# A change to a kernel

A Trainium2 kernel in Tile. Each change is traced through the code before it is run; then its result is given, and at the end why.

## The inputs

From the reference program:

~~~python
D_MODEL = 1024
BATCH = 1
SEQ = 1024
DEPTH = 2
N_A_LAYERS = DEPTH // 2
N_B_LAYERS = DEPTH - N_A_LAYERS
CONV_WIDTH = 31
FOX_HEADS = 16
FOX_HEAD_DIM = D_MODEL // FOX_HEADS
MEM_LEN = 256
MEM_HEADS = 4
MEM_HEAD_DIM = D_MODEL // MEM_HEADS
D_FF = 4 * D_MODEL
Q_BLOCK = 128
RMS_EPS = 1e-6
LN_EPS = 1e-5
kernel_name = "yoco_conformer_fox_hybrid"
_drawn_inputs = setup_inputs
def setup_inputs(seed: int = 0) -> dict:
    key = jax.random.key(seed)
    ks = iter(jax.random.split(key, 40))
    def nrm(shape, scale):
        return jax.random.normal(next(ks), shape, jnp.float32) * scale
    def gain(shape):
        return 1.0 + nrm(shape, 0.05)
    D = D_MODEL
    return {
        "x": nrm((BATCH, SEQ, D), 1.0),
        "mem": nrm((BATCH, MEM_LEN, D), 1.0),
        "norm_mix_g": gain((DEPTH, D)),
        "norm_mem_g": gain((DEPTH, D)),
        "norm_memsrc_g": gain((DEPTH, D)),
        "norm_ff_g": gain((DEPTH, D)),
        "mem_wq": nrm((DEPTH, D, D), D ** -0.5),
        "mem_wk": nrm((DEPTH, D, D), D ** -0.5),
        "mem_wv": nrm((DEPTH, D, D), D ** -0.5),
        "mem_wo": nrm((DEPTH, D, D), 0.5 * D ** -0.5),
        "ff_w1": nrm((DEPTH, D, D_FF), D ** -0.5),
        "ff_w2": nrm((DEPTH, D_FF, D), 0.5 * D_FF ** -0.5),
        "conv_pw1_w": nrm((N_A_LAYERS, D, 2 * D), D ** -0.5),
        "conv_pw1_b": nrm((N_A_LAYERS, 2 * D), 0.02),
        "conv_dw_w": nrm((N_A_LAYERS, CONV_WIDTH, D), CONV_WIDTH ** -0.5),
        "conv_dw_b": nrm((N_A_LAYERS, D), 0.02),
        "conv_ln_g": gain((N_A_LAYERS, D)),
        "conv_ln_b": nrm((N_A_LAYERS, D), 0.02),
        "conv_pw2_w": nrm((N_A_LAYERS, D, D), 0.5 * D ** -0.5),
        "conv_pw2_b": nrm((N_A_LAYERS, D), 0.02),
        "kv_norm_g": gain((D,)),
        "kvf_w": nrm((D, 2 * D + FOX_HEADS), D ** -0.5),
        "fgate_b": 3.0 + nrm((FOX_HEADS,), 0.5),
        "fox_wq": nrm((N_B_LAYERS, D, D), D ** -0.5),
        "fox_wo": nrm((N_B_LAYERS, D, D), 0.5 * D ** -0.5),
        "final_norm_g": gain((D,)),
    }
def setup_inputs(seed=0):
    import zlib
    import numpy as np
    out = dict(_drawn_inputs(seed))
    spreads = {}
    factors = {'norm_mix_g': 3.057,
     'norm_mem_g': 8.0,
     'norm_memsrc_g': 8.0,
     'conv_pw1_b': 7.631,
     'conv_dw_b': 4.435,
     'conv_ln_g': 3.036,
     'conv_ln_b': 8.0,
     'kv_norm_g': 6.351}
    for name, (base, spread) in spreads.items():
        noise = np.random.default_rng([zlib.crc32(name.encode()), seed]).standard_normal(out[name].shape)
        drawn = base * np.exp(spread * noise) if base else spread * noise
        out[name] = __import__('jax').numpy.asarray(drawn.astype(out[name].dtype))
    for name, factor in factors.items():
        out[name] = (out[name] * factor).astype(out[name].dtype)
    return out
~~~

## The kernel

This version passes the check below. Parts that the changes do not touch are left out, as marked.

~~~python
import math
from contextlib import ExitStack, contextmanager
from functools import partial
from collections import defaultdict
from itertools import chain
import concourse.bass as bass
import concourse.tile as tile
from concourse import mybir
from concourse._compat import with_exitstack
from concourse.masks import make_causal_mask, make_identity
F32 = mybir.dt.float32
F32R = mybir.dt.float32r
AF = mybir.ActivationFunctionType
ALU = mybir.AluOpType
AX = mybir.AxisListType
PSUM = bass.MemoryType.PSUM
P = 128
D = 1024
S = 1024
NCH = D // P
HALF = 512
MEM = 256
MEM_HEADS = 4
FF = 4096
FFC = 1024
HEADS = 16
HD = 64
TAPS = 31
PAD = TAPS - 1
SMALL_FIRST = 4000
# ... lines 31 to 42 stand in the diff
COLS = {}
_n = 0
for _name, _w in (
    ("mix0", 8), ("mix1", 8), ("mem0", 8), ("mem1", 8), ("src0", 8), ("src1", 8),
    ("ff0", 8), ("ff1", 8), ("kv", 8), ("final", 8),
    ("pw1_b", 16), ("dw_b", 8), ("ln_g", 8), ("ln_b", 8), ("pw2_b", 8), ("dw_w", 8 * TAPS),
):
    COLS[_name] = _n
    _n += _w
NCOLS = _n
class Halves:
    def __init__(self, pool):
        self.tiles = [
            [pool.tile([P, HALF], F32, name=f"x{c}{t}") for t in range(2)] for c in range(NCH)
        ]
    def __getitem__(self, index):
        _, c, sl = index
        t = sl.start // HALF
        return self.tiles[c][t][:, sl.start - t * HALF : sl.stop - t * HALF]
@with_exitstack
def trunk(ctx, tc, a, out):
    nc = tc.nc
    act, dve, pool, pe = nc.scalar, nc.vector, nc.gpsimd, nc.tensor
    const = ctx.enter_context(tc.tile_pool(name="const", bufs=1))
    wp = ctx.enter_context(tc.tile_pool(name="w", bufs=2))
    dram = ctx.enter_context(tc.tile_pool(name="dram", bufs=1, space=bass.MemoryType.DRAM))
# ... lines 69 to 81 left out
    def in_order():
        traced = nc.cur_bb.bb.instructions
        last = traced[-1]
        yield
        start = next(k for k in reversed(range(len(traced))) if traced[k] is last) + 1
        before = {}
        for i in traced[start:]:
            if i.engine in before:
                tc.add_manual_dep(
                    i, before[i.engine],
                    mybir.DependencyInfo(mybir.DependencyClass.NoSync, mybir.DependencyReason.DATA),
                    reason="in order",
                )
            before[i.engine] = i.name
    xpool = ExitStack()
# ... lines 97 to 99 left out
    def load_x(x, src, sl):
        for c in range(NCH):
            nc.sync.dma_start(x[:, c, sl], src[:, c, sl])
    X = open_x()
    hpool = None
    nrm = ctx.enter_context(tc.tile_pool(name="nrm", bufs=2))
    shift(nrm)
    ps = ctx.enter_context(tc.tile_pool(name="ps", bufs=2, space=PSUM))
    def bank(p):
        return p.tile([P, HALF], F32, name="mm", tag="mm")
    def banks(n):
        return tc.tile_pool(name="pm", bufs=n, space=PSUM)
    def split(hi, lo, src, sub=None):
        act.copy(hi, src)
        (sub or dve).tensor_tensor(lo, src, hi.bitcast(F32), op=ALU.subtract)
    def token_mean(acc):
        m = bank(ps)[:, : acc.shape[-1] // P]
# ... lines 117 to 119 left out
    def spread(v):
        nb = v.shape[-1]
        r = bank(ps)
        with tc.high_priority(offset=SMALL_FIRST):
# ... lines 124 to 129 left out
    def sum_of_squares(chunks):
        n = chunks[0].shape[-1]
        acc = nrm.tile([P, HALF], F32, name="acc", tag="t", bufs=4)[:, :n]
        for c, ch in enumerate(chunks):
            if c == 0:
                act.activation(acc, ch, AF.Square)
            else:
                sq = nrm.tile([P, HALF], F32, name="t", tag="t", bufs=4)[:, :n]
                act.activation(sq, ch, AF.Square)
                dve.tensor_tensor(acc, acc, sq, op=ALU.add)
        return acc
    def inverse_rms(chunks, eps):
        acc = sum_of_squares(chunks)
        with tc.high_priority(offset=SMALL_FIRST):
            return rms_of_sums(acc, eps)
    def rms_of_sums(acc, eps):
        m = token_mean(acc)
        nb = m.shape[-1]
        v = nrm.tile([P, 4], F32, name="v")[:, :nb]
        dve.tensor_scalar(v, m, eps, None, op0=ALU.add)
        r = nrm.tile([P, 4], F32, name="r")[:, :nb]
        pool.tensor_tensor(r, v, mhalf[:, :nb], op=ALU.pow)
        return r
    def by_coming(sl):
        return [X[:, c, sl] for c in ((0, 1, 4, 5, 2, 3, 6, 7) if sl.start == 0 else (0, 1, 4, 5, 6, 7, 2, 3))]
    def rmsnorm_split(tiles, chunks, gain=None, coming=None):
        rb = spread(inverse_rms(coming or chunks, RMS_EPS))
        n = chunks[0].shape[-1]
        for c, ch in enumerate(chunks):
            t = nrm.tile([P, HALF], F32, name="h", tag="t", bufs=4)[:, :n]
            if gain:
                dve.scalar_tensor_tensor(t, ch, col(gain, c), rb, op0=ALU.mult, op1=ALU.mult)
            else:
                dve.tensor_tensor(t, ch, rb, op=ALU.mult)
            split(*tiles[c], t)
    @contextmanager
    def operand_pool():
        nonlocal hpool
        with tc.tile_pool(name="h", bufs=1, reuse_waits="tile") as hpool:
# ... lines 169 to 171 left out
    def normalize(hs, gain, sl):
        rmsnorm_split(
            [[y[:, sl] for y in h] for h in hs], [X[:, c, sl] for c in range(NCH)], gain, by_coming(sl)
        )
    def normalized(gain=None):
        hs = operands()
        for sl in HALVES:
            normalize(hs, gain, sl)
        return hs
    def weights(src, gain=None):
        n = src.shape[-1]
        raw = wp.tile([P, NCH, P], F32, name="raw", tag="raw", bufs=2)[:, :, :n]
        nc.sync.dma_start(raw, src)
# ... lines 185 to 187 left out
        wh = wp.tile([P, NCH, P], F32R, name="wh", tag="wh")[:, :, :n]
        wl = wp.tile([P, NCH, P], F32R, name="wl", tag="wl")[:, :, :n]
        split(wh, wl, raw)
        return wh, wl
    def passes(a, b):
        return ((a[0], b[0]),) if len(a) == 1 else ((a[1], b[0]), (a[0], b[1]), (a[0], b[0]))
    def product(out_ps, terms):
        terms = [p for t in terms for p in passes(*t)]
        for i, (x, y) in enumerate(terms):
            pe.matmul(out_ps, x, y, start=i == 0, stop=i == len(terms) - 1)
# ... lines 198 to 201 left out
    def linear(pm, get, n, hs, evac, sls=HALVES):
        for m in range(n):
            w = get(m)
            for sl in sls:
                t = bank(pm)
                product(t, by_weights(w, hs, sl))
                evac(m, sl, t)
    def linear_by_halves(pm, get, n, hs, evac):
        for sl in HALVES:
            linear(pm, get, n, hs, evac, (sl,))
    def add_to_x(m, sl, t):
        dve.tensor_tensor(X[:, m, sl], t, X[:, m, sl], op=ALU.add)
    def conv_layer(pm, prep):
        with tc.tile_pool(name="conv", bufs=2) as cp:
            for sl in HALVES:
                next(prep)
                load_x(X, a["xT"], sl)
# ... lines 219 to 223 left out
            def layer_norm(s, acc):
                nm = nrm.tile([P, 4], F32, name="nm")
# ... lines 226 to 228 left out
                C = [X[:, m, HALVES[s]] for m in range(NCH)]
                for c in C:
                    dve.tensor_tensor(c, c, nmb, op=ALU.add)
                rb = spread(inverse_rms(C, LN_EPS))
                for m, c in enumerate(C):
                    dve.tensor_tensor(c, c, rb, op=ALU.mult)
                    act.activation(c, c, AF.Silu, bias=col("ln_b", m), scale=col("ln_g", m))
                    split(*(y.rearrange("p (n s) -> p s n", s=2)[:, s, :] for y in ss[m]), c)
            def add_x(m, sl, t):
                x = nrm.tile([P, HALF], F32, name="x", tag="t", bufs=4)
                nc.sync.dma_start(x, a["xT"][:, m, sl])
                dve.scalar_tensor_tensor(
                    X[:, m, sl], t, col("pw2_b", m), x, op0=ALU.add, op1=ALU.add
# ... lines 242 to 273 left out
    def gated_unit(pm, cp, m, ws, hs, u, sl):
        sg = cp.tile([P, HALF], F32, name="sg")
        for j, w in zip((1, 0), ws):
# ... lines 277 to 280 left out
            else:
                dve.scalar_tensor_tensor(
                    u[:, :, sl.start // 2 : sl.stop // 2],
                    t.rearrange("p (n s) -> p s n", s=2), col("pw1_b", m),
                    sg.rearrange("p (n s) -> p s n", s=2), op0=ALU.add, op1=ALU.mult,
                )
    def tap_sums(cp):
        n = TAPS // 2
        w = par[:, COLS["dw_w"] : COLS["dw_w"] + NCH * TAPS].rearrange("p (m t) -> p m t", m=NCH)
        sums = cp.tile([P, NCH, n + 1], F32, name="sums", bufs=1)
        dve.tensor_copy(sums[:, :, n : n + 1], w[:, :, 2 * n :])
        two = w[:, :, : 2 * n].rearrange("p m (t s) -> p m t s", s=2)
        dve.tensor_tensor(sums[:, :, :n], two[:, :, :, 0], two[:, :, :, 1], op=ALU.add)
        return sums
    def convolve(cp, m, u, sums):
# ... lines 296 to 299 left out
        dve.tensor_tensor(d0, even[:, : n + k], odd[:, : n + k], op=ALU.subtract)
        dve.tensor_tensor(d1, even[:, 1 : n + k], odd[:, : n + k - 1], op=ALU.subtract)
        both = cp.tile([P, n], F32, name="both")
        dve.tensor_scalar(
            both, odd[:, :n], sums[:, 0:1], col("dw_b", m), op0=ALU.mult, op1=ALU.add
        )
        for j in range(1, k + 1):
            dve.scalar_tensor_tensor(
                both, odd[:, j : j + n], sums[:, j : j + 1], both, op0=ALU.mult, op1=ALU.add
            )
        out = [X[:, m, sl] for sl in HALVES]
        for s, d, taps in ((0, d0, k + 1), (1, d1, k)):
            y = both
            for j in range(taps):
                w = col("dw_w", m * TAPS + 2 * j + s)
                dve.scalar_tensor_tensor(
                    out[s], d[:, j : j + n], w, y, op0=ALU.mult, op1=ALU.add
                )
                y = out[s]
    mats = [
        (
            dram.tile([P, NCH, D], F32, name=f"mqk{layer}"),
            dram.tile([NCH, P, NCH, P], F32, name=f"mvo{layer}"),
        )
        for layer in range(2)
# ... lines 325 to 327 left out
    def prep_pools(n):
        with tc.tile_pool(name="prep", bufs=2) as pp, tc.tile_pool(name="pps", bufs=n, space=PSUM) as pq:
            yield pp, pq
    def memory_matrices(pp, pq, layer):
        wq, wk, wv, wo = (a[f"mem_{n}{layer}"] for n in ("wq", "wk", "wv", "wo"))
        ad, vd = mats[layer]
        def get(src):
            raw = pp.tile([P, NCH, P], F32, name="praw", bufs=3)
            nc.sync.dma_start(raw, src)
            return raw
        mem = pp.tile([P, NCH, MEM], F32, name="mem", bufs=1)
        nc.sync.dma_start(mem, a["memT"])
        if layer == 0:
            r = inverse_rms([mem[:, c, :] for c in range(NCH)], RMS_EPS)
# ... lines 342 to 344 left out
        for c in range(NCH):
            act.activation(mem[:, c, :], mem[:, c, :], AF.Copy, scale=col(f"src{layer}", c))
        for h in range(MEM_HEADS):
            kv = []
            for w, n in ((wk, "kt"), (wv, "vt")):
                t = bank(pq).rearrange("p (c m) -> p c m", c=2)
                for c in range(2):
                    x = get(w[2 * h + c])
                    product(t[:, c, :], [((x[:, k, :],), (mem[:, k, :],)) for k in range(NCH)])
                o = pp.tile([P, 2, MEM], F32, name=n, bufs=1)
                if w is wk:
                    if layer == h == 0:
                        dve.tensor_copy(rt, r)
                        dve.tensor_copy(rs, spread(r))
                    rb = mem_r[1].unsqueeze(1).to_broadcast([P, 2, MEM])
                    with tc.high_priority(offset=SMALL_FIRST):
                        dve.tensor_tensor(o, t, rb, op=ALU.mult)
                else:
                    act.copy(o, t)
# ... lines 364 to 366 left out
            for j in range(2):
                x = get(wq[h, j])
                for g in range(2):
                    t = bank(pq).rearrange("p (f m) -> p f m", f=2)
                    o = pp.tile([P, 4, P], F32, name="o").rearrange("p (f b) n -> p f (b n)", f=2)
                    for f in range(2):
# ... lines 373 to 375 left out
                        gain = col(f"mem{layer}", 4 * j + 2 * g + f)
# ... lines 377 to 381 left out
            for j in range(2):
                x = get(wo[h, j])
                for mc in range(2):
                    t = bank(pq)
# ... lines 386 to 401 left out
    def mem_attention(layer):
        ad, vd = mats[layer]
        with (
            operand_pool(),
            banks(4) as pm,
            tc.tile_pool(name="mps", bufs=2, space=PSUM) as pq,
            tc.tile_pool(name="mp", bufs=1) as pp,
            tc.tile_pool(name="mt", bufs=2) as tp,
        ):
            A = operands()
            for c in range(NCH):
                raw = wp.tile([P, NCH, P], F32, name="raw", tag="raw", bufs=2)
                nc.sync.dma_start(raw.rearrange("p k n -> p (k n)"), ad[:, c, :])
                split(*A[c], raw.rearrange("p k n -> p (k n)"))
            def scores(xs, sc, blk):
                scale = sc[:, blk : blk + 1]
                for g in range(2):
                    s = bank(pm)
                    product(s, [
                        (
                            [x[:, blk * P : (blk + 1) * P] for x in xs[k]],
                            [y[:, g * HALF : (g + 1) * HALF] for y in A[k]],
# ... lines 424 to 426 left out
                    p = tp.tile([P, HALF], F32, name="p", bufs=3)
                    mx = tp.tile([P, 2], F32, name="mx")
                    dve.reduce_max(mx, s.rearrange("p (h m) -> p h m", h=2), axis=AX.X)
# ... lines 430 to 442 left out
            def transposed(pt, blk, g, p):
                t = bank(pq)
                for i in range(4):
                    pe.transpose(t[:, i * P : (i + 1) * P], p[:, i * P : (i + 1) * P], ident)
                split(
# ... lines 448 to 450 left out
            late = None
            for sl in HALVES:
                sc = tp.tile([P, 16], F32, name="sc")[:, :4]
                r = inverse_rms([X[:, c, sl] for c in range(NCH)], RMS_EPS)
                dve.tensor_scalar(sc, r, 1.0 / math.sqrt(D // MEM_HEADS), None, op0=ALU.mult)
                pt = [pp.tile([P, NCH, HALF], F32R, name=f"pt{x}") for x in "hl"]
                probs = [[x[:, k, :] for x in pt] for k in range(NCH)]
                xs = [[pp.tile([P, HALF], F32R, name=f"xs{x}{c}") for x in "hl"] for c in range(NCH)]
                for c in range(NCH):
                    split(*xs[c], X[:, c, sl])
                for blk in range(4):
                    for g, p in scores(xs, sc, blk):
                        if late:
                            transposed(*late)
                        late = pt, blk, g, p
                early = [(weights(vd[m]), bank(pm)) for m in range(2)]
                half = HALF // 2
                for w, t in early:
                    product(t[:, :half], by_weights(w, probs, slice(0, half)))
                transposed(*late)
                late = None
                for m in range(NCH):
                    w, t = early[m] if m < len(early) else (weights(vd[m]), bank(pq))
                    rest = slice(half if m < len(early) else 0, HALF)
                    product(t[:, rest], by_weights(w, probs, rest))
                    add_to_x(m, sl, t)
    def mlp(layer, copy=None):
# ... lines 478 to 489 stand in the diff
            tc.tile_pool(name="ops", bufs=14, reuse_waits="tile") as op,
            tc.tile_pool(name="mw", bufs=2, reuse_waits="tile") as pw,
            banks(6) as pm,
        ):
# ... lines 494 to 499 stand in the diff
                else:
                    src = w2[(g - UP) // 4, g % 4 + 4 * j]
                r = pw.tile([P, NCH, P], F32, name=f"r{j}")
                nc.sync.dma_start(r, src)
                for i in range(2):
                    raws[g, f"b{i + 1}{j + 1}"] = r[:, 4 * i : 4 * i + 4, :]
            def combine(g, name):
                x, y = {"t1": ("b12", "b11"), "t2": ("b22", "t1"), "t3": ("b22", "b12"), "t4": ("b21", "t2")}[name]
# ... lines 508 to 518 stand in the diff
                    (g, b, x, (g, c), pm)
                    for b, x, c in (("b11", "a11", "c11"), ("b21", "a12", "c11"), ("b12", "a11", "c12"), ("b22", "a12", "c12"))
                ]
            for g in (1, 0):
                for b, x, c in (("b11", "a21", "c21"), ("b12", "a21", "c22"), ("b21", "a22", "c21"), ("b22", "a22", "c22")):
                    if g:
                        again[len(steps)] = {"b11": 4, "b21": 5, "b12": 6, "b22": 7}[b]
                    steps.append((g, b, x, (g, c), pm if g else ps))
# ... lines 527 to 534 stand in the diff
                before[n].append(partial(f, *args))
            def at_end(n, f, *args):
                after[n].append(partial(f, *args))
# ... lines 538 to 549 stand in the diff
                for out, x1, op_, x2 in (
                    (z, y, ALU.add, z), (y, a11, ALU.subtract, y), (a11, z, ALU.subtract, a11), (a12, a12, ALU.subtract, a11),
# ... lines 552 to 563 stand in the diff
                second["rb"] = spread(second["r"])
            def open_operand(x):
                acts[x] = operand()[0]
# ... lines 567 to 598 stand in the diff
                xpool = ExitStack()
                up_tiles.append(up_pool.enter_context(
                    tc.tile_pool(name="mu", bufs=16, side="right", reuse_waits="tile")
                ))
            def squared_relu(v, src=None):
                act.activation(v, v if src is None else src, AF.Relu)
                act.activation(v, v, AF.Square)
# ... lines 606 to 675 stand in the diff
                X = open_x()
                for g in range(4):
                    for c, t in ((g, 0), (g + 4, 0), (g + 4, 1), (g, 1)):
                        nc.sync.dma_start(X[:, c, HALVES[t]], xs[:, c, HALVES[t]])
            inner = {}
            def load_inner(f, x):
                inner[f, x], ts = operand()
                for j, t in enumerate(ts):
                    k = slice(4 * f + 2 * j, 4 * f + 2 * j + 2)
                    if x in SPLIT_FIRST:
                        for i in range(2):
                            nc.sync.dma_start(t[:, i].bitcast(F32), ud[x][:, i, k, :])
# ... lines 688 to 767 stand in the diff
        od = dram.tile([NCH, P, S], F32, name="od")
        w = weights(a["wk"][0], gain="kv")
        hs = normalized()
        xpool.close()
        xpool = ExitStack()
        with (
            tc.tile_pool(name="fa", bufs=2) as bp,
            tc.tile_pool(name="fs", bufs=2, space=PSUM) as p2,
            banks(4) as pm,
        ):
            mask = bp.tile([P, P], F32, name="mask", bufs=1)
            make_causal_mask(nc, mask, mask_val=-1e30)
            maskr, identr = (bp.tile([P, P], F32R, name=n, bufs=1) for n in ("maskr", "identr"))
            dve.tensor_copy(maskr, mask)
            dve.tensor_copy(identr, ident)
            tiles = {}
            project = projections(bp, w, hs, tiles)
            gates = forget_gates(bp, hs, cd)
            next(gates)
            while len(tiles) < 2:
                next(project)
                next(gates, None)
            late = []
            def run(late):
                later = []
                for n, f in late:
# ... lines 794 to 800 left out
            for head in range(HEADS):
                cj = bp.tile([P, S], F32, name="cj")
                nc.sync.dma_start(cj, cd[head : head + 1, :].to_broadcast([P, S]))
                for b in range(8):
                    while head not in tiles:
                        next(project)
                    x = attention_scores(bp, p2, tiles[head], head, b, cj, identr, maskr)
                    late.append((DELAYS[0], partial(attention_transposes, bp, pm, tiles[head], head, b, x, od)))
                    late = run(late)
                    for _ in range(3):
                        next(project, None)
            while late:
                late = run(late)
        hs = operands()
        for m in range(NCH):
            for sl in HALVES:
                o = nrm.tile([P, HALF], F32, name="o", tag="t", bufs=4)
                nc.sync.dma_start(o, od[m, :, sl])
                split(*(x[:, sl] for x in hs[m]), o)
        X = open_x()
        for sl in HALVES:
            load_x(X, xd, sl)
        with banks(6) as pm:
            linear_by_halves(pm, lambda m: weights(a["fox_wo"][m]), NCH, hs, add_to_x)
    def forget_gates(bp, hs, cd):
# ... lines 826 to 828 left out
        z, e, w = (bp.tile([P, S], F32, name="x", bufs=DELAYS[0] + 1)[:HEADS, :] for _ in range(3))
        cn = bp.tile([P, S], F32, name="cj")[:HEADS, :]
        for sl in HALVES:
            t = bank(ps)[:HEADS, :]
            product(t, by_weights(wf, hs, sl))
            dve.tensor_scalar(z[:, sl], t, fb[:, 0:1], None, op0=ALU.add)
# ... lines 835 to 839 left out
        dve.tensor_scalar(w, e, 1.0, None, op0=ALU.add)
        yield
        dve.scalar_tensor_tensor(e, w, -1.0, e, op0=ALU.add, op1=ALU.subtract)
# ... lines 843 to 848 left out
        dve.tensor_tensor(cn, cn, e, op=ALU.subtract)
        yield
        dve.scalar_tensor_tensor(z, z, 0.0, cn, op0=ALU.min, op1=ALU.subtract)
        yield
        dve.tensor_tensor_scan(cn, z, z, 0.0, op0=ALU.add, op1=ALU.bypass)
        nc.sync.dma_start(cd, cn)
    def projections(bp, w, hs, tiles):
        late = []
        parts = ((a["wk"], "kv", put_keys), (a["fox_wq"], "mix1", put_queries), (a["wv"], "kv", put_values))
        order = [(pair, *p) for pair in range(NCH) for p in parts]
        for j, (pair, _, _, put) in enumerate(order):
            if put is put_keys:
                ks = [bp.tile([P, S], F32R, name=f"kh{i}") for i in range(2)]
                kl = [bp.tile([P, S], F32R, name=f"kl{i}", tag="kl", bufs=3) for i in range(2)]
                for i, (_, other) in enumerate(ROWS):
# ... lines 864 to 868 left out
            if j + 1 < len(order):
                p, src, gain, _ = order[j + 1]
                ahead = weights(src[p], gain=gain)
            for sl in HALVES:
                t = bank(ps)
                terms = [p for x in by_weights(w, hs, sl) for p in passes(*x)]
                for n, (x, y) in enumerate(terms):
                    pe.matmul(t, x, y, start=n == 0, stop=n == len(terms) - 1)
                    if n == 8 and late:
                        late.pop()()
# ... lines 879 to 881 left out
                if f:
                    late.append(f)
            if put is put_queries:
# ... lines 885 to 887 left out
        late.pop()()
    def put_keys(bp, sl, t, ks, kl):
        for i, (mine, other) in enumerate(ROWS):
            split(ks[i][mine, sl], kl[i][mine, sl], t[mine, :])
            nc.sync.dma_start(ks[i][other, sl].bitcast(F32), ks[i][mine, sl].bitcast(F32))
    def put_queries(bp, sl, t, qs):
        q = bp.tile([P, HALF], F32, name="q", tag="qv")
        act.activation(q, t, AF.Copy, scale=1.0 / math.sqrt(HD))
        for i, (mine, other) in enumerate(ROWS):
            split(qs[i][mine, sl], qs[i][other, sl], q[mine, :])
    def put_values(bp, sl, t, vs):
        v = bp.tile([P, HALF], F32, name="v", tag="qv")
        act.copy(v, t)
        def transposed():
            t = bank(ps)
            for j in range(4):
                pe.transpose(t[:, j * P : (j + 1) * P], v[:, j * P : (j + 1) * P], ident)
            t4 = t.rearrange("p (b h d) -> p b h d", b=4, h=2)
            for i in range(2):
                o = vs[i][:, sl.start // P : sl.stop // P, :]
                split(o[:, :, :HD], o[:, :, HD:], t4[:, :, i, :])
        return transposed
    def attention_scores(bp, p2, tiles, head, b, cj, identr, maskr):
        kh, kl, qs, _, _ = tiles
# ... lines 912 to 915 left out
        for j in range(0, n, HALF):
            sl = slice(j, min(j + HALF, n))
            last = sl.stop == n
            s = bank(p2)[:, : sl.stop - j]
            pe.matmul(s, qb, kl[:, sl], start=True, stop=False)
            pe.matmul(s, qb, kh[:, sl], start=False, stop=not last)
            if last:
                pe.matmul(s[:, b * P - j :], identr, maskr, start=False, stop=True)
            m = bp.tile([P, 1], F32, name=f"mx{j}")
            dve.tensor_tensor_reduce(x[:, sl], s, cj[:, sl], 1.0, mx, ALU.subtract, ALU.max, m)
# ... lines 926 to 936 left out
    def attention_transposes(bp, pm, tiles, head, b, x, od):
        _, _, _, vs, groups = tiles
        qi = b % 2
        nk = 2 * (b // 2) + 2
        if qi == 0:
            groups[b] = [
                [bp.tile([P, 4, 2 * P], F32R, name=f"pt{x}", bufs=3) for x in "hl"] for _ in range(0, nk, 4)
            ]
        pts = groups[b - qi]
        for g, pt in enumerate(pts):
# ... lines 947 to 949 left out
            t = bank(pm)
# ... lines 951 to 954 left out
            split(*(y[dst] for y in pt), t[:, : w * P].rearrange("p (k q) -> p k q", k=w))
        if qi:
            return partial(attention_output, bp, pm, vs, pts, nk, head, b, od)
    def attention_output(bp, pm, vs, pts, nk, head, b, od):
        o = bank(pm)[:, : 2 * P]
# ... lines 960 to 965 left out
        act.copy(ol, o[HD:, :])
        dve.tensor_tensor(ol, o[:HD, :], ol, op=ALU.add)
# ... lines 968 to 975 left out
    mlp(0, copy=xd)
# ... lines 977 to 980 left out
    for sl in HALVES:
        rb = spread(inverse_rms(by_coming(sl), RMS_EPS))
# ... lines 983 to 1044 left out
~~~

## The check

Each version is built for the chip and then run in the instruction-level simulator with its race detector on. The run must end, and the outputs must be finite and agree with the reference within bounds. A version can fail by a data race, a semaphore race, a deadlock, NaN or inf, wrong values, a read of memory that it has not written, or a refusal by the build. The simulator fills memory that was never written with NaN and refuses most reads of bytes that still belong to an earlier tile. Tile gives a tile its slot at its first write; tiles of one tag take their slots in the order in which the code first writes them, while other ready work may be reordered; a deadlock over slots is found when the kernel is built. The race detector takes semaphore waits and drains, with what follows from them, as order. Queue order serves between TensorE's matmuls and transposes, except in the row-tile case below; on another engine it does not order a compute instruction's write after an earlier compute instruction's read, whatever the distance. It also counts as data races, when nothing orders them, two engines on one PSUM bank and 32-partition quadrant, reads included; two matmuls from different row tiles of one tiling mode into one bank and quadrant; and two Pool instructions in which different Q7 cores both read or both write the same 16 partitions, the cores being counted from each operand's start partition. A wait on an engine's compute instruction covers its earlier compute instructions. Most reads of SBUF or PSUM bytes last written under another tensor's name are refused, padding included.

## Change 1, to the kernel above

~~~diff
--- before.py
+++ after.py
@@ -31,12 +31,12 @@
 PROJECT_STEPS = 3
 DELAYS = (3, 1)
 HALVES = (slice(0, HALF), slice(HALF, S))
-SEVEN = ("a11", "a12", "s2", "s3", "s1", "a22", "s4")
-SEVEN_LAST = ("a11", "a12", "s2", "s1", "s4", "s3", "a22")
+SEVEN = ("a11", "a12", "s2", "s1", "s4", "s3", "a22")
+SEVEN_TURN = ("a11", "a12", "s2", "s3", "s1", "a22", "s4")
 WEIGHT = {"a11": "b11", "a12": "b21", "s2": "t2", "s3": "t3", "s1": "t1", "a22": "t4", "s4": "b22"}
 SUM = {"a11": 0, "a12": 0, "s2": 1, "s3": 1, "a22": 1, "s1": 2, "s4": 2}
-SPLIT_FIRST = ("a11", "a22")
-AHEAD = 5
+SPLIT_FIRST = ("a11", "a12")
+AHEAD = 4
 ROWS = ((slice(0, HD), slice(HD, P)), (slice(HD, P), slice(0, HD)))
 RMS_EPS = 1e-6
 LN_EPS = 1e-5
@@ -478,12 +478,12 @@
         nonlocal X, xpool
         w1, w2 = a[f"ff_w1{layer}"], a[f"ff_w2{layer}"]
         xs = dram.tile([P, NCH, S], F32, name=f"xs{layer}")
+        UP = FF // 256
         ud = {
-            x: dram.tile([P, 2, FF // 256, HALF] if x in SPLIT_FIRST else [P, FF // 256, HALF], F32, name=f"u{x}{layer}")
+            x: dram.tile([P, 2, UP, HALF] if x in SPLIT_FIRST else [P, UP, HALF], F32, name=f"u{x}{layer}")
             for x in SEVEN
         }
-        UP = FF // 256
-        raws, fetched, sums, acts, u, firsts = {}, {}, {}, {}, {}, {}
+        raws, highs, fetched, sums, acts, u, firsts = {}, {}, {}, {}, {}, {}, {}
         before, after = defaultdict(list), defaultdict(list)
         tags = ("wh", "wl", "raw")
         with (
@@ -494,6 +494,8 @@
             def operand():
                 ts = [op.tile([P, 2, 2, HALF], F32R, name="op") for _ in range(2)]
                 return [(t[:, 0, i, :], t[:, 1, i, :]) for t in ts for i in range(2)], ts
+            def low(lo, src, hi):
+                dve.tensor_tensor(lo, src, hi.bitcast(F32), op=ALU.subtract)
             def load_raw(g, j):
                 if g < UP:
                     src = w1[g // 4 * 8 + g % 4 + 4 * j]
@@ -508,11 +510,13 @@
                 t = raws[g, "b12"] if name == "t3" else pw.tile([P, 4, P], F32, name="t", bufs=5)
                 pool.tensor_tensor(t, raws[g, x], raws[g, y], op=ALU.subtract)
                 raws[g, name] = t
-            def fetch(n):
-                g, name = steps[n][:2]
-                w = wp.tile([P, NCH, P], F32R, name="w", tag=tags[len(fetched) % 3], bufs=2)
-                split(w[:, :4, :], w[:, 4:, :], raws[g, name])
-                fetched[n] = w[:, :4, :], w[:, 4:, :]
+            def fetch_high(n):
+                w = wp.tile([P, NCH, P], F32R, name="w", tag=tags[len(highs) % 3], bufs=2)
+                highs[n] = w[:, :4, :], w[:, 4:, :]
+                act.copy(highs[n][0], raws[steps[n][:2]])
+            def fetch_low(n):
+                hi, lo = fetched[n] = highs[n]
+                low(lo, raws[steps[n][:2]], hi)
             steps, again = [], {}
             for g in range(2):
                 steps += [
@@ -527,8 +531,9 @@
             base = {}
             for g in range(2, 2 * UP, 2):
                 base[g] = len(steps)
-                for x in SEVEN if g + 2 < 2 * UP else SEVEN_LAST:
+                for x in SEVEN if g + 2 != UP else SEVEN_TURN:
                     steps += [(g + i, WEIGHT[x], x, (g + i, SUM[x]), pm) for i in range(2)]
+            end = base[2 * UP - 2] + 14
             fetches = [n for n in range(len(steps)) if n not in again]
             last_of = {s[3]: n for n, s in enumerate(steps)}
             def at(n, f, *args):
@@ -538,12 +543,15 @@
             def store_x(t):
                 for c in range(NCH):
                     nc.sync.dma_start(xs[:, c, HALVES[t]], X[:, c, HALVES[t]])
-            def normalized_chunk(c, t, rb, names):
+            def normalized(c, t, rb, names):
                 for k, x in zip((c, c + 4), names):
                     v = X[:, k, HALVES[t]]
                     dve.scalar_tensor_tensor(v, v, col(f"ff{layer}", k), rb, op0=ALU.mult, op1=ALU.mult)
+                    act.copy(acts[x][c][0], v)
+            def lows(c, t, names):
                 for k, x in zip((c, c + 4), names):
-                    split(*acts[x][c], X[:, k, HALVES[t]])
+                    hi, lo = acts[x][c]
+                    low(lo, X[:, k, HALVES[t]], hi)
             second = {}
             def sum_second(c):
                 (a11, y), (a12, z) = ([X[:, k, sl] for sl in HALVES] for k in (c, c + 4))
@@ -552,12 +560,21 @@
                 ):
                     pool.tensor_tensor(out, x1, x2, op=op_)
             def chunk_second(c):
-                normalized_chunk(c, 1, second["rb"], ("a21", "a22"))
-                sum_second(c)
-            def split_sums(c, names):
+                if c < 4:
+                    normalized(c, 1, second["rb"], ("a21", "a22"))
+                if c:
+                    lows(c - 1, 1, ("a21", "a22"))
+                    sum_second(c - 1)
+            def place(x, c):
+                k, t = {"s1": (c + 4, 1), "s3": (c, 1), "s2": (c, 0), "s4": (c + 4, 0)}[x]
+                return X[:, k, HALVES[t]]
+            def highs_of_sums(c, names):
                 for x in names:
-                    k, t = {"s1": (c + 4, 1), "s3": (c, 1), "s2": (c, 0), "s4": (c + 4, 0)}[x]
-                    split(*acts[x][c], X[:, k, HALVES[t]])
+                    act.copy(acts[x][c][0], place(x, c))
+            def lows_of_sums(c, names):
+                for x in names:
+                    hi, lo = acts[x][c]
+                    low(lo, place(x, c), hi)
             def mean_second():
                 second["r"] = rms_of_sums(second["acc"], RMS_EPS)
             def spread_second():
@@ -567,32 +584,35 @@
             at_end(0, mean_second)
             at_end(1, spread_second)
             at(1, store_x, 1)
+            for c in range(5):
+                at(2 + c, chunk_second, c)
             for c in range(4):
-                at(2 + c, chunk_second, c)
-                at(6 + c, split_sums, c, ("s2", "s3", "s1"))
+                at(6 + c, highs_of_sums, c, ("s2", "s3", "s1"))
+                at(7 + c, lows_of_sums, c, ("s2", "s3", "s1"))
             at(14, open_operand, "s4")
             for c in range(4):
-                at(14 + c // 2, split_sums, c, ("s4",))
-            at(3, load_raw, 2, 0)
+                at(14 + c // 2, highs_of_sums, c, ("s4",))
+                at(15, lows_of_sums, c, ("s4",))
+            at(2, load_raw, 2, 0)
             at(3, load_raw, 2, 1)
-            at(11, load_raw, 3, 0)
-            at(11, load_raw, 3, 1)
+            at(10, load_raw, 3, 0)
+            at(10, load_raw, 3, 1)
             for g, b in base.items():
+                late = g == UP
                 if g > 2:
                     for i in range(2):
                         at(b - 13, load_raw, g + i, 0)
-                        at(b - 5, load_raw, g + i, 1)
+                        at(b - 6 + i + 2 * late, load_raw, g + i, 1)
                 for i in range(2):
                     for t in ("t1", "t2"):
-                        at(b - 4, combine, g + i, t)
-                    at(b - 2, combine, g + i, "t3")
-                at(b - 2, combine, g, "t4")
-                at(b, combine, g + 1, "t4")
-            up_pool = ExitStack()
+                        at(b - 4 + late, combine, g + i, t)
+                    at(b - 1, combine, g + i, "t3")
+                at(b, combine, g, "t4")
+                at(b + 1, combine, g + 1, "t4")
+            up_pool, up_tiles = ExitStack(), []
             def tile_of(g, x):
                 u[g, x] = up_tiles[0].tile([P, HALF], F32, name="u")
                 return u[g, x]
-            up_tiles = []
             def open_up():
                 nonlocal xpool
                 xpool.close()
@@ -606,70 +626,91 @@
             def rows(n):
                 g, _, x, key, _ = steps[n]
                 t = sums[key]
+                m = u.get((g, "a21"))
                 if x == "a11":
                     act.copy(tile_of(g, "a21"), t)
-                    return
-                m = u[g, "a21"]
+                elif x == "a12":
+                    act.activation(tile_of(g, "a11"), t, AF.Relu)
+                else:
+                    q = {"s2": "a12", "s4": "a12", "s3": "a22", "s1": "a22", "a22": "a21"}[x]
+                    v = u.get((g, q))
+                    if v is None:
+                        dve.tensor_tensor(tile_of(g, q), t, m, op=ALU.add)
+                    else:
+                        dve.tensor_tensor(v, t, v, op=ALU.add)
+            def squares(n):
+                g, _, x, key, _ = steps[n]
+                order = [s[2] for s in steps[base[g - g % 2] : base[g - g % 2] + 14 : 2]]
                 if x == "a12":
-                    squared_relu(tile_of(g, "a11"), t)
-                elif x in ("s2", "s3"):
-                    dve.tensor_tensor(tile_of(g, {"s2": "a12", "s3": "a22"}[x]), t, m, op=ALU.add)
-                else:
-                    v = {"s1": u[g, "a22"], "a22": m, "s4": u[g, "a12"]}[x]
-                    dve.tensor_tensor(v, t, v, op=ALU.add)
-                    squared_relu(v)
+                    act.activation(u[g, "a11"], u[g, "a11"], AF.Square)
+                elif x in ("s4", "a22", max(("s1", "s3"), key=order.index)):
+                    squared_relu(u[g, {"s4": "a12", "a22": "a21"}.get(x, "a22")])
             def store(g, x):
                 nc.sync.dma_start(ud[x][:, g, :], u.pop((g, x)))
-            def store_split(g, x):
-                v = u[g, x]
-                parts = [up_tiles[0].tile([P, HALF], F32R, name="u") for _ in range(2)]
-                split(*parts, v)
-                for i, y in enumerate(parts):
+            parts = {}
+            def high_inner(g, x):
+                parts[g, x] = [up_tiles[0].tile([P, HALF], F32R, name="u") for _ in range(2)]
+                act.copy(parts[g, x][0], u[g, x])
+            def low_inner(g, x):
+                hi, lo = parts.pop((g, x))
+                low(lo, u[g, x], hi)
+                for i, y in enumerate((hi, lo)):
                     nc.sync.dma_start(ud[x][:, i, g, :], y.bitcast(F32))
-            def inner_sums(g, names, eng=None):
-                eng = eng or pool
+            def split_inner_at(n, g, x):
+                at(n, high_inner, g, x)
+                at(n + 1, low_inner, g, x)
+            def inner_sums(g, names, eng):
                 for x in names:
                     x1, op_, x2 = {
                         "s1": ("a21", ALU.add, "a22"), "s2": ("s1", ALU.subtract, "a11"),
                         "s3": ("a11", ALU.subtract, "a21"), "s4": ("a12", ALU.subtract, "s2"),
                     }[x]
+                    y1, y2 = u[g, x1], u[g, x2]
                     if x == "s3":
-                        u[g, "s3"] = u[g, "a21"]
-                    out = u[g, "s3"] if x == "s3" else tile_of(g, x)
-                    eng.tensor_tensor(out, u[g, x1], u[g, x2], op=op_)
+                        u[g, x] = u[g, "a21"]
+                    else:
+                        tile_of(g, x)
+                    eng.tensor_tensor(u[g, x], y1, y2, op=op_)
             def store_rest(g):
-                for x in SEVEN:
-                    if x not in SPLIT_FIRST:
-                        store(g, x)
-            ALL = ("s1", "s2", "s3", "s4")
-            def first_outputs(keys):
-                for g, c in keys:
-                    squared_relu(tile_of(g, "a" + c[1:]), sums[g, c])
+                for x in ("a22", "s1", "s2", "s3", "s4"):
+                    store(g, x)
+            def first_outputs(g, names, square):
+                for c in names:
+                    x = "a" + c[1:]
+                    if square:
+                        act.activation(u[g, x], u[g, x], AF.Square)
+                    else:
+                        act.activation(tile_of(g, x), sums[g, c], AF.Relu)
+            NEW = ("s1", "s2", "s3", "s4")
             at_end(15, open_up)
-            at_end(15, first_outputs, [(0, "c11"), (0, "c12")])
-            at(16, first_outputs, [(1, "c11"), (1, "c12")])
-            at(17, first_outputs, [(1, "c21"), (1, "c22")])
-            at(18, first_outputs, [(0, "c21"), (0, "c22")])
+            at_end(15, first_outputs, 0, ("c11", "c12"), False)
+            at(16, first_outputs, 1, ("c11", "c12"), False)
+            at(16, first_outputs, 1, ("c21", "c22"), False)
+            at(17, first_outputs, 1, ("c11", "c12", "c21", "c22"), True)
+            at(18, first_outputs, 0, ("c21", "c22"), False)
+            at(18, first_outputs, 0, ("c11", "c12", "c21", "c22"), True)
             for i, g in enumerate((1, 0)):
-                at(18 + i, inner_sums, g, ALL)
+                at(18 + i, inner_sums, g, NEW, pool)
                 for x in SPLIT_FIRST:
-                    at(19 + i, store_split, g, x)
-                at(20 + 2 * i, store_rest, g)
+                    split_inner_at(19 + i, g, x)
+                at(21 + 2 * i, store_rest, g)
             for g, b in base.items():
                 if g >= UP:
                     continue
+                last = g + 2 == UP
                 for i in range(2):
-                    for k in range(len(SEVEN)):
-                        at_end(b + 2 * k + i, rows, b + 2 * k + i)
-                    at(b + 5 + i, store_split, g + i, "a11")
-                    at(b + 10 + i, store_split, g + i, "a22")
-                    if g + 2 < UP:
-                        at(b + 14 + i, inner_sums, g + i, ALL)
-                        at(b + 16 + 2 * i, store_rest, g + i)
+                    for n in range(b + i, b + 14, 2):
+                        at(n + 1, rows, n)
+                        at_end(n + 1, squares, n)
+                    split_inner_at(b + 5 + i, g + i, "a11")
+                    split_inner_at(b + (11 if not last else 15) + i, g + i, "a12")
+                    if not last:
+                        at(b + 15 + i, inner_sums, g + i, NEW, pool)
+                        at(b + 17 + 2 * i, store_rest, g + i)
                     else:
-                        at(b + 12 + i, inner_sums, g + i, ALL[:3], dve)
-                        at(b + 14, inner_sums, g + i, ALL[3:], dve)
-                        at(b + 14, store_rest, g + i)
+                        at(b + 13 + i, inner_sums, g + i, NEW[:3], dve)
+                        at(b + 16, inner_sums, g + i, NEW[3:], dve)
+                        at(b + 16, store_rest, g + i)
             def reload_x():
                 nonlocal X
                 up_pool.close()
@@ -688,80 +729,108 @@
                     else:
                         nc.sync.dma_start(t[:, 1].bitcast(F32), ud[x][:, k, :])
                         inner[f, x, j] = t
-            def split_inner(f, x, j):
+            def high_of_inner(f, x, j):
                 t = inner[f, x, j]
-                split(t[:, 0], t[:, 1], t[:, 1].bitcast(F32))
-            def add_first(g, t=None):
+                act.copy(t[:, 0], t[:, 1].bitcast(F32))
+            def low_of_inner(f, x, j):
+                t = inner[f, x, j]
+                low(t[:, 1], t[:, 1].bitcast(F32), t[:, 0])
+            def add_first(g):
                 for c, h in ((g + 4, 0), (g + 4, 1), (g, 1)):
                     c = X[:, c, HALVES[h]]
                     pool.tensor_tensor(c, c, firsts[g], op=ALU.add)
             def copy_first(g, n):
                 firsts[g] = nrm.tile([P, HALF], F32, name="m", tag="t", bufs=4)
                 act.copy(firsts[g], sums[steps[n][3]])
-            done = defaultdict(int)
             def add_rows(n):
                 g, _, x, key, _ = steps[n]
                 f, g = (g - UP) // 4, g % 4
-                for c, h in {
-                    "a12": ((g, 0),), "s2": ((g + 4, 0),), "s3": ((g + 4, 1),), "s1": ((g + 4, 1),),
-                    "a22": ((g, 1),), "s4": ((g + 4, 0),),
-                }[x]:
-                    v = X[:, c, HALVES[h]]
-                    dve.tensor_tensor(v, sums[key], v, op=ALU.add)
-                    done[f, c, h] += 1
-                    if f == 3 and done[f, c, h] == (2 if c >= 4 else 1) and copy is not None:
-                        nc.sync.dma_start(copy[:, c, HALVES[h]], v)
+                c, h = {
+                    "a12": (g, 0), "s2": (g + 4, 0), "s3": (g + 4, 1), "s1": (g + 4, 1), "a22": (g, 1), "s4": (g + 4, 0),
+                }[x]
+                v = X[:, c, HALVES[h]]
+                dve.tensor_tensor(v, sums[key], v, op=ALU.add)
+                if f == 3 and copy is not None and x in ("a12", "s4", "s3", "a22"):
+                    nc.sync.dma_start(copy[:, c, HALVES[h]], v)
             for f in range(4):
                 lb = base[UP + 4 * f - 2]
-                for k, x in enumerate(SEVEN):
+                for k, x in enumerate(SEVEN if f else SEVEN_TURN):
                     at(lb + 2 * k + 2, load_inner, f, x)
-                for x, ns in (("a12", (6, 8)), ("s2", (9, 11)), ("s3", (12, 14)), ("s1", (16, 18)), ("s4", (20, 22))):
+                for x, ns in (("s2", (8, 10)), ("s1", (12, 13)), ("s4", (16, 17)), ("s3", (19, 20)), ("a22", (22, 23))):
                     for j, n in enumerate(ns):
-                        at(lb + n, split_inner, f, x, j)
+                        at(lb + n, high_of_inner, f, x, j)
+                        at(lb + n + 1, low_of_inner, f, x, j)
             b = base[UP]
-            at(b + 1, reload_x)
+            at(b + 2, reload_x)
             for n in range(b, len(steps)):
                 g, x = steps[n][0], steps[n][2]
                 late = 2 if g < UP + 2 else 0
                 if x == "a11":
-                    at_end(n, copy_first, g % 4, n)
-                    at_end(n + late, add_first, g % 4)
+                    at(n + 1, copy_first, g % 4, n)
+                    at(n + 1 + late, add_first, g % 4)
                 else:
-                    at_end(n + late if x == "a12" else n, add_rows, n)
+                    at(n + 1 + (late if x == "a12" else 0), add_rows, n)
+            accs, squared = {}, {}
+            def square(c, t):
+                q = nrm.tile([P, HALF], F32, name="sq", tag="t", bufs=4)
+                act.activation(q, X[:, c, HALVES[t]], AF.Square)
+                if t in accs:
+                    squared[c, t] = q
+                else:
+                    accs[t] = q
+            def add_square(c, t):
+                if (c, t) in squared:
+                    dve.tensor_tensor(accs[t], accs[t], squared[c, t], op=ALU.add)
+            def mean_first():
+                second["r"] = rms_of_sums(accs[0], RMS_EPS)
+            b = end - 14
+            for t, c, n in (
+                (0, 0, 1), (0, 4, 2), (0, 1, 3), (0, 5, 4), (0, 2, 5), (0, 3, 6), (1, 0, 7), (1, 1, 7), (1, 4, 8), (1, 5, 9),
+                (0, 6, 9), (0, 7, 10), (1, 6, 11), (1, 7, 12), (1, 2, 13), (1, 3, 14),
+            ):
+                at(b + n, square, c, t)
+                at(b + n + (n < 9), add_square, c, t)
+            at_end(b + 10, mean_first)
+            at_end(b + 11, spread_second)
             with in_order():
+                store_x(0)
                 for g in range(2):
                     for j in range(2):
                         load_raw(g, j)
-                store_x(0)
                 rb = spread(rms_of_sums(sum_of_squares([X[:, c, HALVES[0]] for c in range(NCH)]), RMS_EPS))
                 for x in ("a11", "a12", "a21", "a22", "s2", "s3", "s1"):
                     open_operand(x)
-                for c in range(4):
-                    normalized_chunk(c, 0, rb, ("a11", "a12"))
+                for c in range(5):
+                    if c < 4:
+                        normalized(c, 0, rb, ("a11", "a12"))
+                    if c:
+                        lows(c - 1, 0, ("a11", "a12"))
                 for n in fetches[:AHEAD]:
-                    fetch(n)
+                    fetch_high(n)
+                    fetch_low(n)
                 second["acc"] = sum_of_squares([X[:, c, HALVES[1]] for c in range(NCH)])
-                for n, (g, _, x, key, p) in enumerate(steps):
+                for n in range(len(steps) + 1):
                     for f in before[n]:
                         f()
-                    while len(fetched) < len(fetches) and fetches[len(fetched)] <= n + AHEAD:
-                        fetch(fetches[len(fetched)])
-                    first = key not in sums
-                    if first:
-                        sums[key] = bank(p)
-                    if g < UP:
-                        ops = acts[x]
-                    else:
-                        ops = inner[(g - UP) // 4, x]
-                    w = fetched[again.get(n, n)]
-                    terms = [q for k in range(4) for q in passes([y[:, k, :] for y in w], ops[k])]
-                    for i, (y, z) in enumerate(terms):
-                        pe.matmul(
-                            sums[key], y, z, start=first and i == 0,
-                            stop=n == last_of[key] and i == len(terms) - 1, skip_group_check=True,
-                        )
+                    for m, done, f in ((n + AHEAD + 1, highs, fetch_high), (n + AHEAD, fetched, fetch_low)):
+                        while len(done) < len(fetches) and fetches[len(done)] <= m:
+                            f(fetches[len(done)])
+                    if n < len(steps):
+                        g, _, x, key, p = steps[n]
+                        first = key not in sums
+                        if first:
+                            sums[key] = bank(p)
+                        ops = acts[x] if g < UP else inner[(g - UP) // 4, x]
+                        w = fetched[again.get(n, n)]
+                        terms = [q for k in range(4) for q in passes([y[:, k, :] for y in w], ops[k])]
+                        for i, (y, z) in enumerate(terms):
+                            pe.matmul(
+                                sums[key], y, z, start=first and i == 0,
+                                stop=n == last_of[key] and i == len(terms) - 1, skip_group_check=True,
+                            )
                     for f in after[n]:
                         f()
+        return second["rb"], accs[1]
     def fox_layer(xd):
         nonlocal X, xpool
         cd = dram.tile([HEADS, S], F32, name="cd")
~~~

### Trace

1. Hunks in order.
- Constants: `SEVEN` is reordered, `SEVEN_TURN` added, `SPLIT_FIRST` becomes a11/a12, `AHEAD` goes 5 to 4.
- `ud`: the split DRAM tensors are now a11 and a12.
- `fetch` becomes `fetch_high` (ACT) and `fetch_low` (DVE), on the wp tags wh/wl/raw.
- `split` of normalized chunks and sums is separated into high and low parts, a step apart.
- Schedule of `load_raw`/`combine` (tags r0, r1, t).
- `rows`, `squares`, `high_inner`/`low_inner`, `inner_sums`, `store_rest`, `first_outputs`: tag "u" of pool `mu`, `bufs=16`.
- `high_of_inner`/`low_of_inner` on the op tiles, `add_rows` on X.
- New `square`/`add_square`/`mean_first` on nrm tag "t"; one extra pass of the step loop; a return value.

2. Step numbers. Groups 0 and 1 give steps 0..15. UP = 16, and `base[g]` = 16 + 7(g-2), so base[2] = 16, base[4] = 30, base[14] = 100, base[16] = 114, base[30] = 212; `end` = 226 = len(steps). Is a function registered past the loop lost? The largest is `at(b + 14, ...)` = 226, and `range(len(steps) + 1)` reaches it. Closed.

3. Algebra of the new order. Bank 1 accumulates s2, s3, a22; bank 2 accumulates s1, s4. In `rows`, a22 begins as s1 + m and then receives s2+s3 from bank 1, or the reverse in the TURN order: the same sum. a12 is s2 + m, then s1+s4. a21 is m plus the whole of bank 1, after the other uses of m. `rows(n)` is traced at n+1, and the next matmul of that group is at n+2, so each partial sum is read at the right stage. Values agree.

4. Weight slots: three tags, two slots each, six in all. At n, highs reach n+5; index k reuses the slot of index k-6. Index 11 (step 15) is written at n = 10, while fetch 5 is still read by step 10 (`again[10]` = 5). Can that cycle? Step 10's matmuls need fetch 5 and a22, both from earlier ACT and DVE work, so ACT only stalls. Closed.

5. Raw slots. `load_raw(2, 1)` at 3 waits for `fetch_low(7)`, traced at n = 3 just after it; `load_raw(3, 1)` at 10 waits for `fetch_low(15)` at n = 11. Neither DVE instruction depends on a later SP instruction, so SP merely stalls. In the middle, `load_raw(g, 1)` at b'+8 and b'+9 (b' the previous base) follows the last lows of t3 at b'+6 and b'+7; for the late group, b'+10 and b'+11 follow s4's lows at b'+8 and b'+9. Tag t, five slots: t4 of g+1 at b+1 takes the slot of t2 of g, last read at b. Closed.

6. Loaded inner operands. In the SEVEN order s2 is loaded at lb+6 and high at 8; s1 at 8 and 12; s4 at 10 and 16; s3 at 12 and 19; a22 at 14 and 22. With TURN (f = 0), s1 is at 10, s4 at 14, s3 at 8, a22 at 12, all still before their highs. Uses start at lb+18 for s2 and lb+26 for a22, after the lows. Closed.

7. Tag "u", 16 slots, first trips. A slot is taken at the first write, so the low part of `parts` counts only in `low_inner`.
- End of 15: `first_outputs, 0, ("c11", "c12")`: 2 live.
- Before 16: group 1's c11, c12, c21, c22: 6.
- Before 17: squares in place; `rows(16)` copies into group 2's a21: 7.
- Before 18: group 0's c21, c22: 9; `inner_sums(1)` writes s1, s2, s4 (s3 reuses a21): 12; `rows(17)`, group 3's a21: 13.

8. Does any of the 13 end before step 19? Group 1 has a11, a12, a22, s1, s2, s3, s4. a11 and a12 are still read by `low_inner` at 20, and the other five by `store_rest(1)` at 21. Group 0's four feed `inner_sums(0)` at 19 and later. The a21 tiles of groups 2 and 3 are read by later `rows`. None ends.

9. Before 19, by registration:
- `high_inner(1, "a11")` writes its high: 14.
- `high_inner(1, "a12")` writes its high: 15.
- `inner_sums(0, NEW, pool)` writes s1: 16.
- The same call writes s2: a 17th tile.
After these in the tag's order come s4 of group 0, group 2's a11 from `rows(18)`, and at 20 the lows of group 1's a11 and a12.

10. Can something traced later free a slot for the 17th? `low_inner(1, "a11")` would end u[1,a11] and its high, but it first writes its low tile, which needs a slot itself and is behind s2 in the tag's order. `store_rest(1)` writes no u tile and would free five. However, `in_order` chains every traced instruction to the previous one of the same engine; the `nc.sync.dma_start` of `low_inner` at 20 comes before those of `store_rest(1)` at 21 on SP. So `store_rest(1)` waits for a DMA of the low tile, which waits for a slot behind s2, which waits for `store_rest(1)`. A cycle.

11. Is the count calibrated? In the earlier code `store_split(1, "a11")` at 19 found 14 live (13 plus group 2's a11 from the end of 18), wrote high and low to reach exactly 16, and its subtraction and DMAs then freed the source and both parts before the next allocation. `store_rest(1)` at 20 was registered before group 0's split. That code fits exactly in 16. The new code holds source and high across a step, puts `inner_sums(0)` between, and delays `store_rest(1)` to 21; 16 is no longer enough. The Tile pool rule of one tag sharing `bufs` slots applies, since all are named "u".

12. Could another order escape? Pool's s1 and s2 of group 0 depend only on group 0's squares, so nothing delays them until after the lows, and the tag's order forbids it. Even if the low took the 16th slot instead of s1, that would contradict the order in which the code first writes the tag. The cycle does not depend on timing.

13. Remaining: the squares at the end. X[2] half 0 is final at b+3 and squared at b+5; X[6] half 0 at b+9, the `add_rows` being registered first; X[3] half 1 at b+14. The printed callers are unchanged by the diff and do not take the returned values. The copies and subtractions keep the engines and memories of `split`; the direct Relu reads PSUM from ACT, which the Trainium skill's PSUM page allows.

14. Weighing: arithmetic, weight slots, raw slots and inner loads close. The u tag overflows at step 19, on every schedule, and its releases sit behind the blocked write. The forecast is a slot deadlock, found at the build.

Verdict before the run: it deadlocks (chance of passing: 7 in 100).

### Result

The version deadlocked.

~~~text
DeadlockException: Deadlock detected!
Tile u_5449 (needed by I-5450, InstTensorTensor from kernel.py::673) is waiting for a slot of tag 'u' (without tag= or offset=, a tile's tag is its name) of pool 'mu' (bufs=16); all of that tag's slots are held by u_5351, u_5353, u_5357, u_5359, u_5361, u_5363, u_5391, u_5409, u_5411, u_5417, u_5419, u_5422, u_5424, u_5441, u_5444, u_5447.
If the tiles on a line above must be live at the same time, raise bufs= for their tag or give some of them another tag.
  line 1109, in kernel: with tile.TileContext(nc) as tc:
~~~

## Trying a fix

Steps 7 to 10 found it: u_5449 is the 17th tile of tag 'u' in pool 'mu' (bufs=16), blocked at I-5450, likely s2 of group 0. The repair stores group 1 before its lows and delays group 0's sums. Also `low_inner` of group 15 (117) must precede `reload_x` (116).

~~~diff
--- before.py
+++ after.py
@@ -691,8 +691,8 @@
             at(18, first_outputs, 0, ("c11", "c12", "c21", "c22"), True)
             for i, g in enumerate((1, 0)):
-                at(18 + i, inner_sums, g, NEW, pool)
+                at(18 + 2 * i, inner_sums, g, NEW, pool)
+                at(20 + 2 * i, store_rest, g)
                 for x in SPLIT_FIRST:
                     split_inner_at(19 + i, g, x)
-                at(21 + 2 * i, store_rest, g)
             for g, b in base.items():
                 if g >= UP:
@@ -704,5 +704,5 @@
                         at_end(n + 1, squares, n)
                     split_inner_at(b + 5 + i, g + i, "a11")
-                    split_inner_at(b + (11 if not last else 15) + i, g + i, "a12")
+                    split_inner_at(b + (11 if not last else 14) + i, g + i, "a12")
                     if not last:
                         at(b + 15 + i, inner_sums, g + i, NEW, pool)
~~~

Step 19 now adds two highs and group 2's a11 to 13 tiles: exactly 16. At 20 the stores free five before the lows, and group 0's sums, highs and group 3's a11 end at 13. Later trips stay lower. Group 15's last low moves to 116, registered ahead of `reload_x`; its square ends at 114, before the high at 115. The exact fit at 19 and faults hidden in unprinted lines remain the risk. Chance of passing: 85 in 100.

The patched version passed the check.

The run agrees with the recount: the build gets past tag `u` and the checks pass, though it does not print the counts and the patched version was not run on a chip. The patch cures the fault. The high and low parts of each split of an inner operand stay a step apart; group 0's sums start at 20 instead of 19, and the two `store_rest` calls come a step earlier, at 20 and 22. Against the shortage of `u` slots, raising `bufs=` or giving some of the tiles another tag is another place, if SBUF has room. Neither the move of group 0's sums nor the change from 15 to 14 was tested alone, so neither is proven necessary.

## Why change 1 failed

A tile takes its slot at its first write, and the tiles of one tag take them in code order; both rules come from the check's statement. A blocked first write is fatal when the instructions that would free a slot stand behind it. Here `store_rest(1)` stands on SP, through the chain of `in_order`, behind the stores of low tiles whose first writes come after the blocked `s2` in the tag's order. Before the change, `store_split` wrote both parts and stored them at once, group 0's sums came at 18 + i with `store_rest(1)` at 20, and the count just fitted.

The same chain bears on group 15: its `low_inner` would first write and store a tile after `up_pool.close()` and behind the loads of X, which likely take the bytes of that pool. No run reached that point unpatched.

On a chip. The build stops while the instructions are being ordered, so no program exists and nothing reaches a chip.

The trace in hindsight. The forecast was right. Steps 7 to 10 decided it: their count and the order of release hold. Step 1 says too broadly that the parts of the normalized chunks and sums lie a step apart: for chunks 2 and 3 of `s4`, highs and lows are both registered at 15. One phrase of step 12 is also false. It says `s1` and `s2` of group 0 "depend only on group 0's squares"; `s2` also reads `s1`, and `in_order` chains both behind `inner_sums(1)` on Pool. The cycle stands without it. Step 12 also leans on the builder's slot order, which the message bears out. The trace did not compare the last `low_inner` with `reload_x`: by the code, group 15's stood at 117 and `reload_x` at 116. The later raw slots of step 5 and the inner loads of step 6 were not shown to be reached by the failing build, but those lines stand outside the repair and the patched version passes.

To carry over. When a split is spread over two steps so that its source and high part stay live longer, recount the tag's slots at each first write. Then check whether the instructions that would free a slot are chained behind a write that still needs one, and whether the later half still comes before its pool closes.
